# A change to a kernel

A Trainium2 kernel in Tile. Each change is traced through the code before it is run; then its result is given, and at the end why.

## The inputs

From the reference program:

~~~python
D_MODEL = 1024
BATCH = 1
SEQ = 512
DEPTH = 1
MEM_LEN = 256
HEAD_DIM = 64
CHUNK = 128
A_GROUPS = 4
A_WIDTH = D_MODEL // 2
A_GROUP_W = A_WIDTH // A_GROUPS
SWA_HEADS = 4
SWA_KV_HEADS = 2
SWA_WIDTH = SWA_HEADS * HEAD_DIM
SWA_KV_WIDTH = SWA_KV_HEADS * HEAD_DIM
WINDOW = 128
MEM_HEADS = 4
MEM_WIDTH = MEM_HEADS * HEAD_DIM
MIX_WIDTH = A_WIDTH + SWA_WIDTH + MEM_WIDTH
IN_WIDTH = 2 * A_WIDTH + SWA_WIDTH + 2 * SWA_KV_WIDTH + MEM_WIDTH + MIX_WIDTH
N_BUCKETS = 32
MAX_DISTANCE = 128
EPS = 1e-6
NEG = -1e30
CHUNK_2 = 64
Q_BLOCK = 128
N_HEADS = 16
N_KV_HEADS = 4
ROPE_DIM = HEAD_DIM // 4
ROPE_THETA = 500000.0
IDX_HEADS = 8
IDX_DIM = 64
TOPK_MAX = 256
SSD_D_INNER = 2 * D_MODEL
SSD_HEAD_DIM = 64
SSD_HEADS = SSD_D_INNER // SSD_HEAD_DIM
SSD_GROUPS = 4
SSD_STATE = 128
SSD_CONV = 4
SSD_XBC = SSD_D_INNER + 2 * SSD_GROUPS * SSD_STATE
N_EXPERT_GROUPS = 4
EXPERTS_PER_GROUP = 8
EXPERT_TOPK = 2
EXPERT_HIDDEN = 256
Q_W = N_HEADS * HEAD_DIM
IN_PROJ_W = sum(SPLITS)
def setup_inputs(seed=0):
    out = dict(first_inputs(seed))
    for name, value in second_inputs(seed + 1).items():
        if name != "x":
            out[name + "_2"] = value
    return out
def setup_inputs(seed=0):
    import zlib
    import numpy as np
    out = dict(_drawn_inputs(seed))
    spreads = {}
    factors = {'mem_norm_g': 4.134,
     'v_norm_b': 4.674,
     'attn_sinks': 4.891,
     'attn_norm_2': 2.69,
     'q_norm_2': 8.0,
     'k_norm_2': 7.108,
     'idx_k_norm_2': 5.445,
     'conv_b_2': 2.752,
     'ssd_norm_2': 3.827,
     'ffn_norm_2': 2.819,
     'b_route_group_2': 4.547,
     'b_route_expert_2': 5.974,
     'd_skip_2': 2.997}
    for name, (base, spread) in spreads.items():
        noise = np.random.default_rng([zlib.crc32(name.encode()), seed]).standard_normal(out[name].shape)
        drawn = base * np.exp(spread * noise) if base else spread * noise
        out[name] = __import__('jax').numpy.asarray(drawn.astype(out[name].dtype))
    for name, factor in factors.items():
        out[name] = (out[name] * factor).astype(out[name].dtype)
    return out
~~~

## The kernel

This version passes the check below. Parts that the changes do not touch are left out, as marked.

~~~python
from contextlib import ExitStack
from itertools import chain
import numpy as np
import concourse.bass as bass
import concourse.tile as tile
from concourse import mybir
from concourse._compat import with_exitstack
F32 = mybir.dt.float32
F32R = mybir.dt.float32r
BF16 = mybir.dt.bfloat16
I32 = mybir.dt.int32
U32 = mybir.dt.uint32
# ... lines 13 to 16 left out
P = 128
T = 512
NT = 4
# ... lines 20 to 22 left out
def run(gen):
    for _ in gen:
        pass
# ... lines 26 to 34 left out
class Ker:
# ... lines 36 to 46 left out
    def banks(self, mm, aux, acc=1):
# ... lines 48 to 51 left out
        self.ps = self.pss.enter_context(self.tc.tile_pool(name=self.nm("ps"), bufs=2, space=PSUM, reuse_waits="tile"))
    def nm(self, s):
        self.n += 1
        return f"{s}_{self.n}"
    def tb(self, dt=F32):
        t = self.big.tile([P, 1024], dt, tag="tb", name=self.nm("tb"), bufs=self.ntb)
# ... lines 58 to 79 left out
    def pmm(self):
        t = self.ps.tile([P, 512], F32, tag="mm", name=self.nm("pmm"), bufs=self.nb[0])
        return t
    def paux(self):
        self.na4 += 1
        if self.aux4 and self.na4 % 4 == 0:
            return self.pacc()
        return self.ps.tile([P, 512], F32, tag="aux", name=self.nm("paux"), bufs=self.nb[1])
    def pacc(self):
        t = self.ps.tile([P, 512], F32, tag="acc", name=self.nm("pacc"), bufs=self.nb[2])
# ... lines 90 to 99 left out
        on = self.const.tile([P, 2], BF16, name="on16")
# ... lines 101 to 111 left out
        self.ident = self.cst[:, 0:128]
# ... lines 113 to 115 left out
        self.iota1 = self.cst[:, 385:449]
# ... lines 117 to 122 left out
    def rows(self, name, pool, eng=None):
        src = self.a[name]
# ... lines 125 to 131 left out
    def rv(self, name):
        o, n, first = RV[name]
        return (self.rvt1 if first else self.rvt)[:, o:o + n]
    def wsplit(self, raw, pool_lo=False, dve_hi=False, wp=None, later=None):
        nc = self.nc
        wp, nw, tag = wp or (self.wp, self.nw, "")
        hi = wp.tile([P, 1024], F32R, tag="whi" + tag, name=self.nm("whi"), bufs=nw)
        nc.vector.tensor_copy(hi, raw) if dve_hi else nc.scalar.copy(hi, raw)
        lo = wp.tile([P, 1024], F32R, tag="wlo" + tag, name=self.nm("wlo"), bufs=nw)
# ... lines 141 to 146 left out
    def wload(self, key):
        raw = self.tb()
        src = self.a[key[0]]
# ... lines 150 to 171 left out
    def gemm_t(self, units, xh, xl, kts, done, cols=2, n=T):
# ... lines 173 to 176 left out
        for u, ks in zip(units, kts):
            hi, lo = self.wget(*u)
            w = 1024 // len(ks)
            for i, k in enumerate(ks):
                first, last = m == 0, m == nk - 1
# ... lines 182 to 191 left out
    def gemm_t2(self, us, xh, xl, dones):
        nc = self.nc
        ps = [[self.pmm(), self.pmm()] for _ in us]
        for j in range(2):
            ws = [self.wget(*u[j]) for u in us]
# ... lines 197 to 209 left out
    def gemm_th(self, us, xh, xl, done):
        nc = self.nc
        ps = [[self.pmm(), self.pmm()] for _ in us]
        ws = [[self.wget(*x, hold=True) for x in u] for u in us]
# ... lines 214 to 230 left out
    def gemm_rh(self, us, xh, xl, dones):
        nc = self.nc
        ps = [[self.pmm(), self.pmm()] for _ in us]
        ws = [[self.wget(*u[j], hold=True) for u in us] for j in range(2)]
# ... lines 235 to 251 left out
    def gemm_r2(self, us, xh, xl, dones, before=None):
        nc = self.nc
        ps = [[self.pmm(), self.pmm()] for _ in us]
        for j in range(2):
            ws = [self.wget(*u[j]) for u in us]
# ... lines 257 to 271 left out
    def gemm_r(self, units, xh, xl, done, nt=NT):
# ... lines 273 to 292 left out
        return self.tc.manual_schedule(engines=e | {nc.gpsimd.engine} if pool else e) if self.man else ExitStack()
    def split(self, src, g=None, hi=None, lo=None):
# ... lines 295 to 305 left out
    def rms_col(self, ssq, nt, n, eps=EPS, t0=0):
        nc = self.nc
        pc = self.paux()
# ... lines 309 to 325 left out
    def acc_sq(self, acc, src, first, eng=None):
# ... lines 327 to 391 left out
    def rel_bias(self):
# ... lines 393 to 397 left out
        oh = self.t2()[:nb, :384]
# ... lines 399 to 408 left out
        src = bass.AP(tensor=scr.tensor, offset=scr.offset + 127, ap=[[4 * 384 - 1, P], [384, 4], [1, 256]])
# ... lines 410 to 442 left out
    def block1(self):
# ... lines 444 to 468 left out
            def f(pr):
                for t in range(NT):
                    nc.scalar.activation(av[t][:, g * 256:(g + 1) * 256], pr[t], AF.Copy, scale=rcs[0][:, t:t + 1])
# ... lines 472 to 516 left out
            def f(ps):
                qs = [self.t2() for _ in range(2)]
                for q, p in zip(qs, ps):
                    nc.vector.tensor_tensor(q, p, rb, op=ALU.mult)
                for q in qs:
                    for j in range(2):
                        out.append(self.q_stack(q[j * 64:j * 64 + 64], j))
# ... lines 524 to 547 left out
        nc.gpsimd.tensor_tensor(g4(wtri), g4(wsp), self.tri.unsqueeze(1).to_broadcast([P, 4, P]), op=ALU.mult)
# ... lines 549 to 557 left out
        def logits(u):
# ... lines 559 to 564 left out
            for i in range(2):
# ... lines 566 to 575 left out
                hs = slice(2 * i, 2 * i + 2)
# ... lines 577 to 585 left out
            nm = self.sm([P, 4], "anm")
            nc.vector.tensor_scalar(nm, mx, -1.0, None, op0=ALU.mult)
            st[u] = [L3, wk, mx, nm]
        def expo(u):
            L3, wk, mx, nm = st[u]
# ... lines 591 to 593 left out
            if u[0] == 0:
                es = self.sm([P, 4], "aes")
# ... lines 596 to 642 left out
            def f(ps):
                us = [self.t2() for _ in range(2)]
                for u, p in zip(us, ps):
                    nc.vector.tensor_tensor(u, p, rb, op=ALU.mult)
                ss = []
                for c in range(2):
                    gi = 2 * g + c
                    pm = self.paux()
                    for t in range(NT):
                        nc.tensor.matmul(pm[:, t * P:(t + 1) * P], vc[t][:, gi * P:(gi + 1) * P],
                                         wtri[:, gi * P:(gi + 1) * P], start=True, stop=True)
                    s = self.t2()
                    nc.vector.tensor_tensor(g4(s), g4(pm), bsp[:, gi:gi + 1].to_broadcast([P, 4, P]), op=ALU.add)
                    ss.append(s)
                self.gelu2(us)
                for u, s in zip(us, ss):
                    nc.vector.scalar_tensor_tensor(s, s, 0.5, u, op0=ALU.mult, op1=ALU.mult)
                    ya.append(s)
# ... lines 661 to 663 left out
            def f(ps):
                zs = self.silu_from(ps, rbh)
                for c, z in enumerate(zs):
                    k = 2 * g + c
                    y = ya[k] if k < 4 else (ob if k < 6 else oc)[:, (k % 2) * 512:(k % 2 + 1) * 512]
                    nc.gpsimd.tensor_tensor(z, z, y, op=ALU.mult)
                for z in zs:
                    h, l = self.split(z)
                    yh.append(h)
                    yl.append(l)
            return f
        z = [self.gemm_t(u1(7 + g), hh, hl, KK, z_done(g)) for g in range(4)]
        units = [(0, n) for n in range(NT)] + [(1, n) for n in range(NT)]
# ... lines 677 to 684 left out
        for k in range(8):
            if k % 2 == 0:
                xt = self.tL() if k < 6 else self.t4()
# ... lines 688 to 693 left out
            def f(ps, ts=slice(0, T)):
                for c in range(2):
                    k = 2 * g + c
                    nc.vector.tensor_copy(os_[k][:, ts], ps[c][:, ts])
                    if g == 3 and ts.start == 0:
                        osq.append(self.t2())
                    self.acc_sq(osq[max(k - 5, 0)][:, ts], ps[c][:, ts], k in (0, 6, 7))
# ... lines 701 to 705 left out
        for h, _ in enumerate(self.gemm_th([uo(2), uo(3)], yh, yl, lambda g, p, ts: o_done(2 + g)(p, ts))):
# ... lines 707 to 748 left out
    def block2(self, hh, hl, ssq):
# ... lines 750 to 759 left out
            def f(pr):
                for t in range(NT):
                    nc.scalar.activation(dst(t), pr[t], AF.Copy, scale=r["c"][:, t:t + 1])
# ... lines 763 to 780 left out
            def f(ps):
                t_ = self.t2()
                nc.vector.tensor_tensor(t_, ps[0], rbh, op=ALU.mult)
                nc.scalar.activation(t_, t_, AF.Tanh)
                nc.scalar.dma_start(self.gd[i], t_)
# ... lines 786 to 967 left out
        units = [(kv, c, b) for kv in range(4) for c in range(2) for b in range(NT)]
        pr = prep_all()
# ... lines 970 to 979 left out
    def ssd_prep(self):
        nc, tc = self.nc, self.tc
        dtr = self.misc[:, :, 72:104]
        big = lambda n: self.c2.tile([P, NT, 32], F32, name=n)
# ... lines 984 to 1005 left out
        nw = 24 * 5
# ... lines 1007 to 1020 left out
        pr = self.paux()
# ... lines 1022 to 1056 left out
            def f(ps):
                if i == 0:
                    d["xs"], d["y"] = self.t8(), self.t8()
                self.conv_silu(ps, (4 * g + 2 * i, 4 * g + 2 * i + 1), (d["xs"][:, 2 * i], d["xs"][:, 2 * i + 1]), rb)
                for j in (2 * i, 2 * i + 1):
                    nc.scalar.activation(d["y"][:, j], d["xs"][:, j], AF.Copy, scale=self.pv("d_skip", 4 * g + j))
# ... lines 1063 to 1065 left out
            def f(ps):
                self.silu_from(ps, rbh, d["z"][2 * i:2 * i + 2])
# ... lines 1068 to 1073 left out
    def ssd_chain(self, g, need):
# ... lines 1075 to 1077 left out
        hs = slice(8 * g, 8 * g + 8)
# ... lines 1079 to 1082 left out
        def s0(c):
# ... lines 1084 to 1096 left out
            pc = self.paux()
# ... lines 1098 to 1104 left out
            if c < NT - 1:
                bt = s["bt"] = self.ms([P, P], "bt")
                nc.scalar.copy(bt, pc[:, P:2 * P])
                xe = s["xe"] = self.t2()
# ... lines 1109 to 1120 left out
        def s2(c):
# ... lines 1122 to 1124 left out
            py = self.pacc()
# ... lines 1126 to 1156 left out
        pr = self.bcast_rows(r, NT)
# ... lines 1158 to 1170 left out
            def f(ps):
                for i in range(2):
                    m = self.mB[2 * c + i]
                    if g == 0:
                        nc.scalar.copy(m, ps[i])
                    else:
                        nc.vector.tensor_tensor(m, ps[i], m, op=ALU.add)
                if then:
                    then(c)
# ... lines 1180 to 1208 left out
            def f(ps):
                for t_, p in zip(ma[2 * g:2 * g + 2], ps):
                    nc.vector.scalar_tensor_tensor(t_, t_, 1.0, p, op0=ALU.add, op1=ALU.mult)
# ... lines 1212 to 1222 left out
        for _ in range(4):
# ... lines 1224 to 1239 left out
    def block2c(self, mh, ml):
        nc, a, pool = self.nc, self.a, self.p4
        wr = pool.tile([P, 8, 36], F32, name="wr")
        nc.scalar.dma_start(wr, a["wroute"])
        grow = self.rows("ffn_row", pool)
        for k in range(8):
            nc.gpsimd.tensor_scalar(wr[:, k], wr[:, k], self.pv("ffn_g", k), None, op0=ALU.mult)
        self.hth = [self.tb(F32R) for _ in range(4)]
        self.htl = [self.tb(F32R) for _ in range(4)]
        self.ssq3 = [pool.tile([P, T], F32, name="ssq3")]
# ... lines 1250 to 1255 left out
        def done(g, ps, ts=slice(0, T)):
# ... lines 1257 to 1266 left out
        def logits(g, t0, n, ks=None):
            for k in ks or (2 * g, 2 * g + 1):
                for t in range(t0, t0 + n):
                    nc.tensor.matmul(pl[:, t * 36:(t + 1) * 36], xs[k][:, t * P:(t + 1) * P], wr[:, k],
                                     start=(k == 0 and t == 0), stop=(k == 7), skip_group_check=True)
        def rows(g, t0, n):
            for k in (2 * g, 2 * g + 1):
# ... lines 1274 to 1276 left out
                nc.scalar.copy(self.acc[:, t0:t0 + n, ks], v(pt))
                hf = self.t2()[:, :n * P]
                nc.vector.tensor_tensor(v(hf), v(pt), grow[:, ks].unsqueeze(1).to_broadcast([P, n, P]), op=ALU.mult)
                c = k % 2 * 512 + t0 * P
                c = slice(c, c + n * P)
                nc.scalar.copy(self.hth[k // 2][:, c], hf)
# ... lines 1283 to 1285 left out
        run(self.gemm_t2([uo(0), uo(1)], mh, ml, [lambda ps: done(0, ps), lambda ps: done(1, ps)]))
# ... lines 1287 to 1295 left out
                rows(2, ts.start // P, 2)
        last = []
        self.route_start()
        gt = self.gemm_th([uo(2), uo(3)], mh, ml, half)
        next(gt)
# ... lines 1301 to 1306 stand in the diff
        ts = slice(256, 512)
        pc = self.rms_sum(self.ssq3[:1], 2, False)
        with self.norm1(True):
            done(3, last, ts)
            hf = self.hf()
            v = lambda x: x.rearrange("p (t d) -> p t d", t=2)
            pts, hs, cs = {}, {}, {}
            for k in (6, 7):
                pts[k] = self.tpose([xs[k][:, t * P:(t + 1) * P] for t in (2, 3)])[:, :256]
                hs[k] = hf[:, k % 2 * 256:k % 2 * 256 + 256]
                cs[k] = slice(k % 2 * 512 + 256, k % 2 * 512 + 512)
                nc.vector.tensor_tensor(v(hs[k]), v(pts[k]), grow[:, k * P:(k + 1) * P].unsqueeze(1).to_broadcast([P, 2, P]),
# ... lines 1319 to 1321 left out
            self.rms_sum(self.ssq3[1:], 2, True, pc)
            logits(3, 2, 2, (7,))
            r = self.route(1, pc)
            next(r)
            for k in (6, 7):
                nc.scalar.copy(self.hth[3][:, cs[k]], hs[k])
                nc.gpsimd.tensor_tensor(self.htl[3][:, cs[k]], hs[k], self.hth[3][:, cs[k]], op=ALU.subtract)
            for k in (6, 7):
                nc.scalar.copy(self.acc[:, 2:4, k * P:(k + 1) * P], v(pts[k]))
            run(r)
            self.route_end()
    def route_start(self):
        pool = self.pa
        tl = lambda n, w, dt=F32: pool.tile([P, NT, w], dt, name=n)
        kp = lambda n, w: self.pa.tile([P, NT, w], F32, name=n)
        self.r = dict(lg=kp("lg", 36), gm=kp("gm", 1), v8=kp("v8", 8), ei=kp("ei", 2), oh=[kp("oh0", 32), kp("oh1", 32)],
                      eq=tl("eq", 4), gi=tl("gi", 1), em=tl("em", 32), i8=tl("i8", 8, U32), mb=tl("mb", 32, BF16),
                      mx=pool.tile([P, 2], F32, name="mx"))
    def rms_sum(self, ssq, t0, last=True, pc=None):
        first = pc is None
        if first:
            pc = self.paux()
        for i, s in enumerate(ssq):
            for t in range(2):
                self.nc.tensor.matmul(pc[:, t:t + 1], s[:, (t0 + t) * P:(t0 + t + 1) * P], self.ones[:, 0:1],
                                      start=(first and i == 0 and t == 0), stop=(last and i == len(ssq) - 1), skip_group_check=True)
        return pc
    def hf(self):
        return self.p4.tile([P, T], F32, tag="hf", name=self.nm("hf"), bufs=1)
    def route(self, h, pc):
# ... lines 1352 to 1354 left out
        lg, gm, v8, ei, eq, gi, em, i8, mb = (self.r[n][:, ts] for n in ("lg", "gm", "v8", "ei", "eq", "gi", "em", "i8", "mb"))
        oh = [o[:, ts] for o in self.r["oh"]]
        c = self.sm([P, 4], "rc")
        nc.vector.tensor_scalar(c[:, :2], pc[:, :2], 1.0 / 1024, EPS, op0=ALU.mult, op1=ALU.add)
# ... lines 1359 to 1366 left out
        nc.vector.tensor_tensor(eq, gl, gm.to_broadcast([P, 2, 4]), op=ALU.is_equal)
        nc.vector.scalar_tensor_tensor(eq, eq, -64.0, iota[:, 0:4].unsqueeze(1).to_broadcast([P, 2, 4]), op0=ALU.mult, op1=ALU.add)
        nc.vector.tensor_reduce(gi, eq, axis=AX.X, op=ALU.min)
        nc.vector.tensor_tensor(eq, eq, gi.to_broadcast([P, 2, 4]), op=ALU.not_equal)
# ... lines 1371 to 1380 left out
        nc.vector.tensor_tensor(mb, oh[0], oh[1], op=ALU.add)
# ... lines 1382 to 1391 left out
        nc.vector.tensor_tensor(self.posm[:, ts], pp[:, :64].rearrange("p (t e) -> p t e", t=2), mb, op=ALU.mult)
        nc.vector.tensor_reduce(self.r["mx"][:, h:h + 1], pp[:, 64:96], axis=AX.X, op=ALU.max)
        r8 = rc[:, :2].unsqueeze(2).to_broadcast([P, 2, 8])
        for i in (4, 5):
            w6 = self.wc[:, ts].rearrange("p t j (b e) -> p t j b e", e=6)[:, :, :, :, i]
            nc.gpsimd.tensor_copy(w6[:, :, 0], r8)
            nc.gpsimd.tensor_tensor(w6[:, :, 1], r8, w6[:, :, 0], op=ALU.subtract)
    def route_end(self):
# ... lines 1400 to 1403 left out
        pt = self.paux()
        for t in range(NT):
            nc.tensor.transpose(pt[:32, t * P:(t + 1) * P], self.posm[:, t], self.ident)
        nc.vector.tensor_copy(self.posT, pt[:32])
    def route_rest(self):
# ... lines 1409 to 1413 left out
        nc.vector.tensor_tensor(ge, r["lg"][:, :, 0:4], r["gm"].to_broadcast([P, NT, 4]), op=ALU.subtract)
# ... lines 1415 to 1425 left out
        tmp, tm2 = (pool.tile([P, 256], F32, tag="th", name=self.nm("th"), bufs=2)[:, :P].rearrange("p (t e) -> p t e", e=32)
                    for _ in range(2))
        wc = self.wc
        for j, o in enumerate((tmp, tm2)):
            nc.vector.tensor_tensor(o, r["oh"][j], w[:, :, j:j + 1].to_broadcast([P, NT, 32]), op=ALU.mult)
        nc.vector.tensor_tensor(tmp, tmp, tm2, op=ALU.add)
        w4 = wc.rearrange("p t j (b e) -> p t j b e", e=6)[:, :, :, :, 0:4]
# ... lines 1433 to 1437 left out
    def route_slots(self):
# ... lines 1439 to 1441 left out
        tmp = self.px.tile([P, 256], F32, tag="th", name=self.nm("th"), bufs=2)[:, :P].rearrange("p (t e) -> p t e", e=32)
        sl = tl("sl", 2)
        for j in range(2):
            nc.vector.tensor_tensor(tmp, r["oh"][j], self.posm, op=ALU.mult)
            nc.vector.tensor_reduce(sl[:, :, j], tmp, axis=AX.X, op=ALU.add)
        kp = lambda n, dt=F32: self.px.tile([P, NT, 2], dt, name=n)
        self.row1, self.has1 = kp("row1", I32), kp("has1")
# ... lines 1449 to 1455 stand in the diff
        nc.vector.tensor_scalar(sl[:, 0:2], sl[:, 0:2], -1.0, 1.0, op0=ALU.mult, op1=ALU.add)
        nc.vector.tensor_scalar(sl[:, 2:4], sl[:, 2:4], 64.0, None, op0=ALU.subtract)
        sf = tl("sf", 2)
        nc.vector.tensor_scalar(sf, sl, 1.0, 1.0, op0=ALU.max, op1=ALU.subtract)
        nc.vector.tensor_scalar(sf[:, 0:2], sf[:, 0:2], -1.0, 223.0, op0=ALU.mult, op1=ALU.add)
        nc.vector.tensor_scalar(sf[:, 2:4], sf[:, 2:4], 224.0, None, op0=ALU.add)
# ... lines 1462 to 1482 stand in the diff
        w = self.pg.tile([P, 4, 4], F32, tag="wcol", name=self.nm("wcol"), bufs=2)
        for i in range(8):
            q, e = divmod(i, 4)
            for h in range(2):
                o = i % 2 * 64 + h * 32
                nc.gpsimd.tensor_copy(w[o:o + 32, i // 2, 0:2], wrow[e * 32:e * 32 + 32, 2 * h + q, e:5:4 - e])
        nc.vector.tensor_scalar(w[:, :, 2], w[:, :, 1], 0.5, None, op0=ALU.mult)
        nc.vector.tensor_tensor(w[:, :, 3], w[:, :, 2], w[:, :, 0], op=ALU.mult)
        for i in range(4):
            self.wcol[4 * b + i] = w[:, i, 1:2], w[:, i, 2:3], w[:, i, 3:4]
        yield
    def slots_t(self, p):
        nc = self.nc
        sel = self.pg.tile([32, P], F32R, tag="sel2", name=self.nm("sel2"), bufs=2)
        nc.gpsimd.tensor_copy(sel.rearrange("p (e s) -> p e s", e=2),
# ... lines 1498 to 1508 stand in the diff
            for d in range(8):
                if h == 0:
                    self.xtile(xe)
# ... lines 1512 to 1518 stand in the diff
                yield
    def gather(self, oh, n, xe):
        nc = self.nc
        w = n * 32
        for d in range(8):
            self.xtile(xe)
            pg = self.paux()
            for t in range(NT):
# ... lines 1527 to 1533 stand in the diff
            yield 1
    def gate_up(self, pg, ws, xe, e, i):
        nc = self.nc
        for j in range(2):
            d = 2 * i + j
            for h, w in enumerate(ws):
                nc.tensor.matmul(pg[h * 64:h * 64 + 64], xe[d][:, e + h], w[:, j * 512:(j + 1) * 512], start=(d == 0), stop=(d == 7))
    def act_t(self, pg, r, rh, n=P):
        nc = self.nc
        th = self.pg.tile([P, 256], F32, tag="th", name=self.nm("th"), bufs=2)[:n]
        nc.scalar.activation(th, pg[:n, :256], AF.Tanh, scale=rh[:n])
        nc.vector.scalar_tensor_tensor(th, th, 1.0, pg[:n, :256], op0=ALU.add, op1=ALU.mult)
        nc.vector.scalar_tensor_tensor(th, pg[:n, 256:], r[:n], th, op0=ALU.mult, op1=ALU.mult)
        yield
        pt = self.paux()
        for k in range(2):
            nc.tensor.transpose(pt[:, k * n:(k + 1) * n], th[:, k * P:(k + 1) * P], self.ident[:n, :n])
        ac = self.pg.tile([P, 2, P], F32, tag="ac", name=self.nm("ac"), bufs=2)
        nc.scalar.copy(ac[:, :, :n], pt[:, :2 * n].rearrange("p (k s) -> p k s", k=2))
        yield ac
    def down(self, py, ws, ac, k):
        nc = self.nc
        for q in range(2):
            for h, w in enumerate(ws):
                nc.tensor.matmul(py[q][h * 64:h * 64 + 64], ac[:, k, h * 64:h * 64 + 64], w[:, q * 512:(q + 1) * 512],
                                 start=(k == 0), stop=(k == 1))
    def ytile(self, dt=F32):
        return self.pg.tile([P, 1024], dt, tag="y", name=self.nm("y"), bufs=self.ny)
    def y_store(self, p, py):
        nc = self.nc
        w = self.wcol[p][2]
        y = self.ytile()
        nc.scalar.activation(y[:, :512], py[0], AF.Copy, scale=w)
        nc.vector.tensor_scalar(y[:, 512:], py[1], w, None, op0=ALU.mult)
        nc.scalar.dma_start(self.y1d[p * P:(p + 1) * P], y)
    def y_fetch(self, t):
# ... lines 1570 to 1588 stand in the diff
        self.ys[p] = list(zip(hs, ls))
    def finish(self):
        nc = self.nc
        pos = {}
        def mm(q, t, ps, first, last):
            po = pos[q, t]
# ... lines 1595 to 1618 stand in the diff
            s = slice(q * 512, (q + 1) * 512)
            for t in range(NT):
                po = self.paux()
                ys = [(self.ohT[p], y) for p in ps for y in self.ys[p][q]]
                for n, (o, y) in enumerate(ys):
                    nc.tensor.matmul(po, o[:, t * P:(t + 1) * P], y, start=(n == 0), stop=(n == len(ys) - 1))
                a = self.acc[:, t, s]
                nc.vector.tensor_tensor(a, po, a, op=ALU.add)
                yield 1
    def mraw(self, src, i=0):
        if i < self.nraw:
            t = self.tb()
        elif i < self.nraw + 2 * self.nw:
            t = self.wp.tile([P, 1024], F32, tag=("whi", "wlo")[i % 2], name=self.nm("wr"), bufs=self.nw)
        else:
            t = self.pr.tile([P, 1024], F32, tag="rx", name=self.nm("rx"), bufs=self.nrx)
        self.nc.sync.dma_start(t, src)
        return t
    def moe_start(self):
        self.units = []
        for p in range(17):
# ... lines 1640 to 1724 stand in the diff
        sh = lambda shape, n: self.pg.tile(shape, F32, tag=n, name=self.nm(n), bufs=1)
        with tc.If(cnt > 32):
            ec = self.const.tile([P, 1], F32, name="ec")
            wb = self.const.tile([P, 1], F32, name="wb")
            nc.vector.memset(ec, 0.0)
            with tc.For_i(0, 32, 1) as e:
                nc.vector.memset(wb, 32.0)
                with tc.For_i(1, 8, 1) as w:
                    sel = sh([P, 32], "sel")
                    nc.vector.tensor_scalar(sel, self.iota[:, :32], ec, None, op0=ALU.is_equal)
                    pe, me = sh([P, NT], "pe"), sh([P, NT], "me")
                    t3 = self.pg.tile([P, 256], F32, tag="th", name=self.nm("th"), bufs=2)[:, :P].rearrange("p (t e) -> p t e", e=32)
                    sb = sel.unsqueeze(1).to_broadcast([P, NT, 32])
                    nc.vector.tensor_tensor(t3, self.posm, sb, op=ALU.mult)
                    nc.vector.tensor_reduce(pe, t3, axis=AX.X, op=ALU.add)
                    nc.vector.tensor_tensor(t3, self.r["oh"][0], self.r["oh"][1], op=ALU.add)
                    nc.vector.tensor_tensor(t3, t3, sb, op=ALU.mult)
# ... lines 1742 to 1751 stand in the diff
                    run(self.gather(oh, 1, xe))
                    we = a["we"][bass.ds(e, 1)].rearrange("e i p n -> (e i) p n")
# ... lines 1754 to 1760 stand in the diff
                        nc.vector.tensor_reduce(rs[i * 32:i * 32 + 32], pc[:32, i * 4:i * 4 + 4].rearrange("p (j e) -> p e j", j=2),
                                                axis=AX.X, op=ALU.add)
                    rh = sh([P, 2], "rh")
                    nc.vector.tensor_scalar(rh[:64], rs[:64], 0.5, None, op0=ALU.mult)
                    pg = self.pmm()
                    for i in range(4):
                        self.gate_up(pg, [self.mraw(we[i])], xe, 0, i)
                    *_, ac = self.act_t(pg, rs[:, 0:1], rh[:, 0:1], 64)
                    py = [self.pmm() for _ in range(2)]
                    for i in range(2):
                        self.down(py, [self.mraw(we[4 + i])], ac, i)
                    o = self.pg.tile([P, 1024], F32, tag="y", name=self.nm("yo"), bufs=self.ny)
                    o = o[:, :512], o[:, 512:]
                    for q in range(2):
                        nc.scalar.activation(o[q][:64], py[q][:64], AF.Copy, scale=rh[:64, 0:1])
# ... lines 1776 to 1781 left out
            for t in range(NT):
                x = self.acc[:, t]
                for j in range(2):
                    y = self.pr.tile([P, 1024], F32, tag="rx", name=self.nm("rx"), bufs=self.nrx)
# ... lines 1786 to 1789 left out
PV, RV = {}, {}
def host(inp):
    f = lambda n: np.ascontiguousarray(np.asarray(inp[n]))
    A = {}
    tt = lambda m: np.ascontiguousarray(m.T.reshape(8, P, -1).transpose(1, 0, 2))
    A["xT"] = tt(f("x")[0])
    A["memT"] = tt(f("mem")[0])
    def units(w, kk=4, cols=256):
# ... lines 1798 to 1802 left out
    A["w1"] = units(np.concatenate([av, sk, sv, sq, mq, au, z], axis=1))
    A["wm"] = units(f("w_mem_kv")[0])
    A["wo1"] = units(f("w_out")[0])
# ... lines 1806 to 1815 left out
    A["w2"] = units(np.concatenate(cols, axis=1))
    A["wg"] = units(np.concatenate([ga, gb], axis=1), 8, P)
    A["wab"] = units(f("w_attn_branch_2")[0])
    A["wsb"] = units(f("w_ssd_branch_2")[0])
    A["wo2"] = units(f("w_out_2")[0])
    wr = np.concatenate([f("w_route_group_2")[0], f("w_route_expert_2")[0]], axis=1)
    A["ffn_row"] = f("ffn_norm_2")
    A["wroute"] = np.ascontiguousarray(wr.reshape(8, P, 36).transpose(1, 0, 2))
    we = np.empty((32, 6, P, 1024), np.float32)
# ... lines 1825 to 1829 left out
    we[:, 4:] = f("w_down_2")[0].reshape(32, 2, P, 1024)
    A["we"] = we
    m = np.concatenate([ik, iw, dt, np.zeros((1024, 24), np.float32)], axis=1)
    A["w2m"] = units(m, 8, P)[0]
    inv = (np.float32(500000.0) ** (-np.arange(8, dtype=np.float32) * np.float32(2.0) / np.float32(16))).astype(np.float32)
    ang = (np.arange(T, dtype=np.float32)[:, None] * inv[None, :]).astype(np.float64)
# ... lines 1836 to 1843 left out
    ok = (dist >= 0) & (dist < 128)
    A["bmask"] = np.where(ok, 0.0, NEG)[None, :].astype(np.float32)
    A["onehot"] = ((b[None, :] == np.arange(32)[:, None]) & ok).astype(np.float32)
# ... lines 1847 to 1851 left out
    def addp(name, v):
        nonlocal off
        PV[name] = off
        m = np.ascontiguousarray(v.reshape(-1, P).T)
# ... lines 1856 to 1868 left out
    def addr(name, v, first=False):
        v = v.reshape(1, -1)
        RV[name] = (sum(r.shape[1] for r in rv[first]), v.shape[1], first)
        rv[first].append(v)
# ... lines 1873 to 1884 left out
    return A
@with_exitstack
def tile_kernel(ctx, tc, aps, out, seq=None):
    k = Ker(ctx, tc, aps, seq)
    k.setup()
# ... lines 1890 to 1900 stand in the diff
    with pool("p1", "right") as k.px:
        k.nt2, k.nt4, k.nL = 32, 2, 3
        st = k.block1()
    with ExitStack() as c2, ExitStack() as cb:
        k.c2 = c2.enter_context(pool("c2", "left"))
# ... lines 1906 to 1909 left out
        k.mB = [pb.tile([P, T], F32, name=f"mB{i}") for i in range(8)]
        k.mm = [pb.tile([P, T], F32, name=f"mm{i}") for i in range(8)]
        with pool("p3", "right") as k.px:
# ... lines 1913 to 1919 left out
            k.pa = ctx.enter_context(pool("pa", "left"))
            k.pr = ctx.enter_context(pool("pr", "left"))
            k.acc = k.pa.tile([P, NT, 1024], F32, name="acc")
            for n, dt in (("wts2", F32), ("slot2", I32)):
                setattr(k, n, k.pa.tile([P, NT, 2], dt, name=n))
            k.posm = k.pa.tile([P, NT, 32], F32, name="posm")
            k.wc = k.pa.tile([P, NT, 2, 48], F32R, name="wc")
            k.posT = k.pa.tile([32, T], F32R, name="posT")
            k.maxc = k.pa.tile([P, 1], I32, name="maxc")
# ... lines 1929 to 1931 left out
    with pool("p5", "right") as k.pg:
        k.px = k.pg
# ... lines 1934 to 1937 left out
def build(arrays, seq=None):
# ... lines 1939 to 1942 left out
    out = nc.dram_tensor("out_0_dram", (T, 1024), F32, kind="ExternalOutput").ap()
# ... lines 1944 to 1946 left out
def kernel(**inputs):
    from concourse.bass_utils import run_bass_kernel_spmd as _run
    arrays = host(inputs)
    _, seq = build(arrays)
    nc, _ = build(arrays, seq)
    r = _run(nc, [{f"in_{n}_dram": v for n, v in arrays.items()}], core_ids=[0])
    return r.results[0]["out_0_dram"].reshape(1, T, 1024)
~~~

## The check

Each version is built for the chip and then run in the instruction-level simulator with its race detector on. The run must end, and the outputs must be finite and agree with the reference within bounds. A version can fail by a data race, a semaphore race, a deadlock, NaN or inf, wrong values, a read of memory that it has not written, or a refusal by the build. The simulator fills memory that was never written with NaN and refuses most reads of bytes that still belong to an earlier tile. Tile gives a tile its slot at its first write; tiles of one tag take their slots in the order in which the code first writes them, while other ready work may be reordered; a deadlock over slots is found when the kernel is built. The race detector takes semaphore waits and drains, with what follows from them, as order. Queue order serves between TensorE's matmuls and transposes, except in the row-tile case below; on another engine it does not order a compute instruction's write after an earlier compute instruction's read, whatever the distance. It also counts as data races, when nothing orders them, two engines on one PSUM bank and 32-partition quadrant, reads included; two matmuls from different row tiles of one tiling mode into one bank and quadrant; and two Pool instructions in which different Q7 cores both read or both write the same 16 partitions, the cores being counted from each operand's start partition. A wait on an engine's compute instruction covers its earlier compute instructions. Most reads of SBUF or PSUM bytes last written under another tensor's name are refused, padding included.

## Change 1, to the kernel above

~~~diff
--- before.py
+++ after.py
@@ -1301,6 +1301,7 @@
         logits(3, 0, 2)
         for _ in self.route(0, self.rms_sum(self.ssq3, 0)):
             pass
+        self.oh0 = self.oh_half(0, 0)
         rows(3, 0, 2)
         run(gt)
         self.moe_start()
@@ -1449,7 +1450,7 @@
         rw, ok = tl("rw", 2), self.has1
         nc.vector.tensor_scalar(ok, sl, 1.0, None, op0=ALU.is_ge)
         nc.vector.scalar_tensor_tensor(ok, sl, 64.0, ok, op0=ALU.is_le, op1=ALU.mult)
-        nc.vector.scalar_tensor_tensor(ok, r["ei"], 24.0, ok, op0=ALU.is_lt, op1=ALU.mult)
+        nc.vector.scalar_tensor_tensor(ok, r["ei"], 16.0, ok, op0=ALU.is_lt, op1=ALU.mult)
         nc.vector.scalar_tensor_tensor(rw, r["ei"], 64.0, sl, op0=ALU.mult, op1=ALU.add)
         nc.vector.scalar_tensor_tensor(rw, rw, -1.0, ok, op0=ALU.add, op1=ALU.mult)
         nc.vector.tensor_copy(self.row1, rw)
@@ -1462,21 +1463,24 @@
         nc.vector.scalar_tensor_tensor(sf, r["ei"], 448.0, sf, op0=ALU.mult, op1=ALU.add)
         nc.vector.tensor_copy(self.slot2, sf)
         nc.vector.scalar_tensor_tensor(self.wts2, sl, 1.0, w, op0=ALU.is_ge, op1=ALU.mult)
+    def oh_half(self, b, h):
+        nc = self.nc
+        o = (self.pg if h else self.pa).tile([P, 2, 256], F32R, tag=f"slot{h}", name=self.nm("oh"), bufs=1)
+        i = self.iota1[:, h * 32:h * 32 + 32].unsqueeze(1).to_broadcast([P, 8, 32])
+        for t in range(2):
+            nc.vector.tensor_tensor(o[:, t].rearrange("p (e s) -> p e s", s=32), i,
+                                    self.posm[:, 2 * h + t, 8 * b:8 * b + 8].unsqueeze(2).to_broadcast([P, 8, 32]),
+                                    op=ALU.is_equal)
+        return o
     def prep(self, b):
         nc = self.nc
-        oh = self.pg.tile([P, NT, 256], F32R, tag="oh", name=self.nm("oh"), bufs=1)
-        for t in range(NT):
-            i = self.iota1[:, t // 2 * 32:t // 2 * 32 + 32]
-            nc.vector.tensor_tensor(oh[:, t].rearrange("p (e s) -> p e s", s=32),
-                                    i.unsqueeze(1).to_broadcast([P, 8, 32]),
-                                    self.posm[:, t, 8 * b:8 * b + 8].unsqueeze(2).to_broadcast([P, 8, 32]),
-                                    op=ALU.is_equal)
+        oh = self.oh_half(b, 0) if b else self.oh0, self.oh_half(b, 1)
         yield oh
         pc = self.paux()
         for q in range(2):
             for t in range(NT):
                 o = 12 * (t // 2 * 2 + q)
-                nc.tensor.matmul(pc[:, o:o + 12], oh[:, t, q * P:(q + 1) * P], self.wc[:, t, :, 12 * b + 6 * q:12 * b + 6 * q + 6],
+                nc.tensor.matmul(pc[:, o:o + 12], oh[t // 2][:, t % 2, q * P:(q + 1) * P], self.wc[:, t, :, 12 * b + 6 * q:12 * b + 6 * q + 6],
                                  start=(t % 2 == 0), stop=(t % 2 == 1))
         wrow = self.pg.tile([P, 4, 6], F32, tag="wrow", name=self.nm("wrow"), bufs=1)
         nc.vector.tensor_reduce(wrow, pc[:, :48].rearrange("p (q j e) -> p q e j", q=4, j=2), axis=AX.X, op=ALU.add)
@@ -1498,11 +1502,15 @@
                               self.ident[:32, 2 * p:2 * p + 2].unsqueeze(2).to_broadcast([32, 2, 64]))
         pt = self.paux()
         nc.tensor.matmul(pt, sel, self.posT, start=True, stop=True)
-        o = self.pg.tile([P, T], F32R, tag="ohT", name=self.nm("ohT"), bufs=self.no)
+        if p % 2 == 0:
+            self.oht = self.pg.tile([P, 2 * T], F32R, tag="ohT", name=self.nm("ohT"), bufs=self.no)
+        o = self.oht[:, p % 2 * T:p % 2 * T + T]
         nc.vector.tensor_scalar(o, pt, self.iotac, None, op0=ALU.is_equal)
         self.ohT[p] = o
     def xtile(self, xe):
-        xe.append(self.pg.tile([P, 8, 64], F32, tag="xe", name=self.nm("xe"), bufs=self.nxe))
+        if len(xe) % 2 == 0:
+            self.xt = self.pg.tile([P, 2, 8, 64], F32, tag="xe", name=self.nm("xe"), bufs=self.nxe)
+        xe.append(self.xt[:, len(xe) % 2])
     def gather_h(self, oh, xe):
         nc = self.nc
         for h in range(2):
@@ -1512,7 +1520,7 @@
                 pg = (self.pmm if d % 2 else self.paux)()[:, :256]
                 for t in (2 * h, 2 * h + 1):
                     for j, src in enumerate((self.hth, self.htl)):
-                        nc.tensor.matmul(pg, src[d // 2][:, d % 2 * 512 + t * P:d % 2 * 512 + (t + 1) * P], oh[:, t],
+                        nc.tensor.matmul(pg, src[d // 2][:, d % 2 * 512 + t * P:d % 2 * 512 + (t + 1) * P], oh[h][:, t % 2],
                                          start=(t % 2 == 0 and j == 0), stop=(t % 2 == 1 and j == 1))
                 (nc.vector.tensor_copy if h and d % 2 else nc.scalar.copy)(
                     xe[d][:, :, h * 32:h * 32 + 32], pg.rearrange("p (e s) -> p e s", s=32))
@@ -1527,7 +1535,7 @@
                 h = t // 2 * w
                 for j, src in enumerate((self.hth, self.htl)):
                     nc.tensor.matmul(pg[:, h:h + w], src[d // 2][:, d % 2 * 512 + t * P:d % 2 * 512 + (t + 1) * P],
-                                     oh[:, t, :w], start=(t % 2 == 0 and j == 0), stop=(t % 2 == 1 and j == 1))
+                                     oh[t // 2][:, t % 2, :w], start=(t % 2 == 0 and j == 0), stop=(t % 2 == 1 and j == 1))
             (nc.scalar.copy if d % 2 else nc.vector.tensor_copy)(
                 xe[d][:, :n].rearrange("p e (h s) -> p h e s", h=2),
                 pg[:, :2 * w].rearrange("p (h e s) -> p h e s", h=2, s=32))
@@ -1570,19 +1578,15 @@
         nc = self.nc
         x = self.acc[:, t]
         for j in range(2):
-            y = self.ytile()
+            y = self.yf[t % 2 * 2 + j]
             nc.gpsimd.indirect_dma_start(out=y, out_offset=None, in_=self.y1d, in_offset=bass.IndirectOffsetOnAxis(
                 ap=self.row1[:, t, j:j + 1], axis=0))
             nc.vector.scalar_tensor_tensor(x, y, self.has1[:, t, j:j + 1], x, op0=ALU.mult, op1=ALU.add)
     def y_split(self, p, py):
         nc = self.nc
         w = self.wcol[p][2]
-        if p < 14:
-            q4 = [self.pg.tile([P, 512], F32R, tag="xe", name=self.nm("yq"), bufs=self.nxe) for _ in range(4)]
-            hs, ls = q4[:2], q4[2:]
-        else:
-            h, l = self.ytile(F32R), self.ytile(F32R)
-            hs, ls = ([x[:, :512], x[:, 512:]] for x in (h, l))
+        h, l = self.ytile(F32R), self.ytile(F32R)
+        hs, ls = ([x[:, :512], x[:, 512:]] for x in (h, l))
         for q in range(2):
             nc.scalar.activation(hs[q], py[q], AF.Copy, scale=w)
             nc.vector.scalar_tensor_tensor(ls[q], py[q], w, hs[q], op0=ALU.mult, op1=ALU.subtract)
@@ -1595,24 +1599,32 @@
             ys = [(self.ohT[p], y) for p in ps for y in self.ys[p][q]]
             for n, (o, y) in enumerate(ys):
                 nc.tensor.matmul(po, o[:, t * P:(t + 1) * P], y, start=(first and n == 0), stop=(last and n == len(ys) - 1))
-        fold = self.fold
-        for q in range(2):
-            for t in range(NT):
-                pos[q, t] = self.pmm() if q else self.paux()
-                if (q, t) in fold:
-                    nc.tensor.matmul(pos[q, t], self.ident, self.acc[:, t, q * 512:(q + 1) * 512], start=True, stop=False)
-                mm(q, t, (14,), (q, t) not in fold, False)
-                yield 1
-        for q in range(2):
+        def early(q, t):
+            pos[q, t] = self.pmm() if q else self.paux()
+            if (q, t) in self.fold:
+                nc.tensor.matmul(pos[q, t], self.ident, self.acc[:, t, q * 512:(q + 1) * 512], start=True, stop=False)
+            mm(q, t, (14,), (q, t) not in self.fold, False)
+        def late(q, t):
             s = slice(q * 512, (q + 1) * 512)
-            for t in range(NT):
-                mm(q, t, (15,), False, True)
-                a = self.acc[:, t, s]
-                if (q, t) in fold:
-                    nc.scalar.copy(a, pos[q, t])
-                else:
-                    nc.vector.tensor_tensor(a, pos[q, t], a, op=ALU.add)
-                nc.sync.dma_start(self.out[t][:, s], a)
+            mm(q, t, (15,), False, True)
+            a = self.acc[:, t, s]
+            if (q, t) in self.fold:
+                nc.scalar.copy(a, pos[q, t])
+            else:
+                nc.vector.tensor_tensor(a, pos[q, t], a, op=ALU.add)
+            nc.sync.dma_start(self.out[t][:, s], a)
+        for t in range(NT):
+            early(0, t)
+        yield 1
+        for t in (0, 1):
+            early(1, t)
+        for t in range(NT):
+            late(0, t)
+        for t in (0, 1):
+            late(1, t)
+        for t in (2, 3):
+            early(1, t)
+            late(1, t)
     def scatter(self, ps):
         nc = self.nc
         for q in range(2):
@@ -1640,85 +1652,103 @@
             self.units += [(e, j) for j in range(4) for e in (2 * p, 2 * p + 1) if p < 16]
             self.units += [(e, j) for j in (4, 5) for e in (2 * p - 2, 2 * p - 1) if p]
         self.mr, self.mf = {}, 0
-        for _ in range(self.nraw + self.nrx):
+        n, m = self.nraw + self.nrx, 2 * self.nw
+        self.first = [*range(self.nraw), *range(self.nraw + m, n + m), *range(self.nraw, self.nraw + m)]
+        self.extra = [("y", self.ny)] * 3 + [("xe", self.nxe)] * 4 + [("ohT", self.no)] * 2
+        self.at = {}
+        for _ in range(n):
             self.moe_fetch()
     def moe_fetch(self):
-        if self.mf < len(self.units):
-            e, i = self.units[self.mf]
-            n = self.nraw + self.nrx + 2 * self.nw
-            first = self.mf < self.nraw + self.nrx
-            k = self.mf % n
-            k = k if k < self.nraw else k + 2 * self.nw if k < self.nraw + self.nrx else k - self.nrx
-            self.mr[e, i] = self.mraw(self.a["we"][e, i], k)
+        u = self.mf
+        if u < len(self.units):
+            e, i = self.units[u]
+            n, m = len(self.first), len(self.extra)
+            if n <= u < n + m:
+                tag, bufs = self.extra[u - n]
+                t = self.pg.tile([P, 1024], F32, tag=tag, name=self.nm("wr"), bufs=bufs)
+                self.nc.sync.dma_start(t, self.a["we"][e, i])
+            else:
+                t = self.mraw(self.a["we"][e, i], self.first[(u if u < n else u - m) % n])
+            self.mr[e, i] = t
+            self.at[e, i] = n <= u < n + m
             self.mf += 1
     def moe(self):
         self.ohT, self.wcol, self.ys = {}, {}, {}
-        for _ in range(2 * self.nw):
+        with self.tc.manual_schedule(engines={self.nc.tensor.engine}):
+            self.moe_body()
+    def moe_body(self):
+        for _ in range(2 * self.nw + len(self.extra)):
             self.moe_fetch()
         pre = self.prep(0)
         oh = next(pre)
         xe, xn = [], []
-        gg = self.gather_h(oh, xe)
-        run(gg)
+        run(self.gather_h(oh, xe))
         self.route_rest()
-        run(pre)
-        at, ac, py = {}, {}, {}
-        work = []
+        at, py = {}, {}
+        gg = iter(())
         def pair(p, j):
-            ws = [self.mr.pop((2 * p + h, j)) for h in range(2)]
-            for _ in range(2):
-                self.moe_fetch()
+            es = [(2 * p + h, j) for h in range(2)]
+            ws = [self.mr.pop(e) for e in es]
+            for e in es:
+                if not self.at[e]:
+                    self.moe_fetch()
             return ws
-        def some(n):
+        def some(gen, n):
             for _ in range(n):
-                while work and next(work[0], 0) == 0:
-                    work.pop(0)
-                if not work:
-                    break
-        one = lambda f: iter([f() or 1])
+                next(gen, None)
         for p in range(17):
+            g, i = divmod(p, 4)
             if p < 16:
-                g, i = divmod(p, 4)
                 if i == 0 and p:
-                    some(100)
                     xe = xn
                 pg = self.pmm()
                 for j in range(4):
                     self.gate_up(pg, pair(p, j), xe, 2 * i, j)
+                if p == 0:
+                    run(pre)
                 at[p] = self.act_t(pg, *self.wcol[p][:2])
                 next(at[p])
                 if p == 1:
                     self.route_slots()
-                if i == 0 and g < 3:
-                    pre = self.prep(g + 1)
-                    oh = next(pre)
-                elif i == 1 and g < 3:
-                    run(pre)
-                    xn = []
-                    work.append(self.gather(oh, 8, xn))
-                if p == 14:
-                    for k in range(12, 16):
-                        self.slots_t(k)
-                if p == 15:
-                    work.append(self.scatter((12, 13)))
+            if p == 16:
+                fin = self.finish()
+                next(fin)
             if p:
-                ac[p - 1] = next(at.pop(p - 1))
-                some(3 if p < 16 else 100)
-                if p == 16:
-                    work.append(self.finish())
+                if p == 1:
+                    ac = next(at.pop(0))
                 py = [self.pmm() for _ in range(2)]
                 for k in range(2):
-                    self.down(py, pair(p - 1, 4 + k), ac[p - 1], k)
-                    if p == 16:
-                        some(2)
-                if p < 13:
+                    self.down(py, pair(p - 1, 4 + k), ac, k)
+                if p < 9:
                     self.y_store(p - 1, py)
                 else:
                     self.y_split(p - 1, py)
-                if p in (13, 14):
-                    for t in range(2):
-                        self.y_fetch(2 * (p - 13) + t)
-        some(100)
+                if p < 16:
+                    ac = next(at.pop(p))
+            if p == 16:
+                run(fin)
+                break
+            if g < 3:
+                if i == 0:
+                    pre = self.prep(g + 1)
+                    oh = next(pre)
+                elif i == 1:
+                    run(pre)
+                else:
+                    if i == 2:
+                        xn = []
+                        gg = self.gather(oh, 8, xn)
+                    some(gg, 4)
+            if p > 7 and i % 2 == 0:
+                for k in (p, p + 1):
+                    self.slots_t(k)
+            if p > 9:
+                run(self.scatter((p - 2,)))
+            if p == 12:
+                self.yf = [self.pg.tile([P, 1024], F32, tag="xe", name=self.nm("yf"), bufs=self.nxe) for _ in range(4)]
+            if p in (12, 13):
+                for t in range(2):
+                    self.y_fetch(2 * (p - 12) + t)
     def moe_more(self):
         nc, a, tc = self.nc, self.a, self.tc
         cnt = nc.values_load(self.maxc[0:1, 0:1], min_val=0, max_val=T)
@@ -1742,10 +1772,10 @@
                     nc.vector.tensor_reduce(me, t3, axis=AX.X, op=ALU.add)
                     nc.vector.scalar_tensor_tensor(pe[:, 0:2], pe[:, 0:2], wb, me[:, 0:2], op0=ALU.add, op1=ALU.mult)
                     nc.vector.scalar_tensor_tensor(pe[:, 2:4], pe[:, 2:4], wb, me[:, 2:4], op0=ALU.subtract, op1=ALU.mult)
-                    oh = self.pg.tile([P, NT, 256], F32R, tag="oh", name=self.nm("oh"), bufs=1)
+                    oh = [(self.pg if h else self.pa).tile([P, 2, 256], F32R, tag=f"slot{h}", name=self.nm("oh"), bufs=1) for h in range(2)]
                     for h in range(2):
                         nc.vector.tensor_tensor(
-                            oh[:, 2 * h:2 * h + 2, 0:32],
+                            oh[h][:, :, 0:32],
                             self.iota1[:, 32 * h:32 * h + 32].unsqueeze(1).to_broadcast([P, 2, 32]),
                             pe[:, 2 * h:2 * h + 2].unsqueeze(2).to_broadcast([P, 2, 32]), op=ALU.is_equal)
                     xe = []
@@ -1754,7 +1784,7 @@
                     pc = self.paux()
                     for t in range(NT):
                         h = t // 2 * 4
-                        nc.tensor.matmul(pc[:32, h:h + 4], oh[:, t, 0:32], self.wc[:, t, :, 4:6],
+                        nc.tensor.matmul(pc[:32, h:h + 4], oh[t // 2][:, t % 2, 0:32], self.wc[:, t, :, 4:6],
                                          start=(t % 2 == 0), stop=(t % 2 == 1))
                     rs = sh([P, 2], "rs")
                     for i in range(2):
@@ -1890,11 +1920,11 @@
     k.out = out.rearrange("(t p) d -> t p d", p=P)
     pool = lambda n, side: tc.tile_pool(name=n, bufs=1, side=side, reuse_waits="tile")
     k.y2d = tc.dram_tile([32 * 448, 1024], F32, name="scr_y2")
-    k.y1d = tc.dram_tile([24 * 64, 1024], F32, name="scr_y1")
+    k.y1d = tc.dram_tile([16 * 64, 1024], F32, name="scr_y1")
     k.nw, k.nrw, k.n8, k.lo_dve, k.ntb, k.nraw = 4, 3, 4, 2, 13, 5
-    k.fold = [(0, 0)]
+    k.fold = [(0, 3), (1, 1)]
     k.pq = None
-    k.nrx, k.ny, k.nxe, k.no = 5, 5, 16, 4
+    k.nrx, k.ny, k.nxe, k.no = 5, 5, 8, 2
     k.man = True
     k.big = ctx.enter_context(pool("big", "left"))
     k.wp = ctx.enter_context(pool("wp", "left"))
~~~

### Trace

1. Hunks in diff order.
 - `block2c`: adds `self.oh0 = self.oh_half(0, 0)` after `route(0, ...)`.
 - `route_slots`: the `has1` limit moves from 24 to 16 experts.
 - `oh_half`/`prep`: one `oh` of [P,4,256] becomes two [P,2,256], tags `slot0` (pool `pa`) and `slot1` (pool `pg`).
 - `slots_t`: `ohT` becomes a pair tile of 2T columns. `xtile`: `xe` becomes a pair tile [P,2,8,64].
 - `gather_h`, `gather`: index `oh[t // 2][:, t % 2]`.
 - `y_fetch` uses `self.yf`; `y_split` always takes two `y` tiles.
 - `finish`: reordered into `early`/`late`. `moe_start`, `moe_fetch`: nine extra weight tiles on tags `y`, `xe`, `ohT`.
 - `moe`: TensorE under `manual_schedule`, new loop body.
 - `moe_more`: split `oh`. Setup: `y1d` 1024 rows, `fold`, `nxe` 8, `no` 2.

2. `oh0`. It reads `self.posm[:, 0:2, 0:8]` and `iota1[:, 0:32]`. `posm[:, ts]` for the first half is written in `route(0, ...)`, which the `for ... pass` loop runs to its end just before. `pa` is open there, since `route_start` takes tiles from it. In `oh = self.oh_half(b, 0) if b else self.oh0, self.oh_half(b, 1)` the conditional binds tighter than the comma, so the result is a pair. The second half reads `posm[:, 2:4]`, written by `route(1, pc)`, completed by `run(r)`. All bytes are written before being read.

3. `slot0` and `slot1`, one buffer each. `prep(1)` rewrites both at the end of p=0. Readers of the first pair are `gather_h` and the `pc` matmuls in `run(pre)`, both coded earlier. `prep(1)`'s pair is read by `run(pre)` at p=1 and `gather` at p=2 and 3; `prep(2)` writes at p=4. `prep(3)` writes at p=8, after the p=6,7 gather. No wait points forward.

4. Space. `xe`: 16 × 2 KiB before, 8 × 4 KiB now. `ohT`: 4 × 2 KiB, then 2 × 4 KiB. `oh` gives 4 KiB back in `pg`, `slot1` takes 2 KiB there and `slot0` 2 KiB in `pa`. In the last phase the sum is equal. `pa` is 2 KiB larger while `p4` is open; that total cannot be formed because the sizes are left out.

5. Weight fetches. n = 5 + 5 = 10, m = 8. `first` is 0..4, 13..17, 5..12, length 18. `moe_start` fetches units 0..9 (five `tb`, five `rx`). `moe_body` fetches 8 + 9 = 17 more: units 10..17 in `whi`/`wlo`, 18..20 in `y`, 21..24 in `xe`, 25 and 26 in `ohT`. The `tb` count is 8 (`hth`, `htl`) + 5 = 13 = `ntb`.
 Popping unit 0 fetches u=27: (27−9)%18 = 0, the same place. Popping 17 fetches 44, place 17. Units 18..26 fetch nothing. Popping 27 fetches 45, place 0. A later pop of k has k+18 units fetched, up to 192. Can a pop miss its key? Units are listed as gates of p, then downs of p−1, and the loop pops in that order; it cannot. The fetch is coded before the matmuls that read the outgoing tile, but it needs only their completion, and they do not need it.

6. `xe`, 8 slots. Written in order: units 21..24, then four tiles of `gather_h`, filling 8. The gather at p=2,3 takes the slots of units 21..24, whose last readers are p=2's `gate_up`, coded before `some(gg, 4)`. The gather at p=6,7 takes set 0, read at p=0..3. The gather at p=10,11 takes set 1, read at p=4..7. `yf` at p=12 takes set 2, read at p=8..11. Each set gets 4 + 4 = 8 `next` calls, eight `d` values. With TensorE in code order, does any matmul wait on a slot freed by a later matmul? None here.
 Every `xe[d]` is filled over 8 × 64 before use: both `h` halves by `gather_h`, or the `(h s)` view in `gather`.

7. `ohT`, 2 slots. Units 25, 26 are read at p=2. Pair 8/9 is written at p=8 and 10/11 at p=10. Pair 12/13 at p=12 needs 8/9 free: `scatter((9,))` ran at p=11. Pair 14/15 at p=14 needs 10/11 free: `scatter((11,))` ran at p=13. `finish` reads only 14 and 15.

8. `y`, 5 slots. Units 18..20 take three; `y_store(0)` and `y_store(1)` take the rest. `y_store(2)` at p=3 waits for unit 18, read by the down at p=1. `y_split(8)` at p=9 takes two and `y_split(9)` at p=10 two. `y_split(10)` at p=11 takes the fifth and one that `scatter((8,))` freed at p=10. At p=16 `ys[14]` holds two, `ys[13]` was freed at p=15, and `y_split(15)` gets its two. No cycle.

9. Which pairs go where? `y_store` runs for p<9, pairs 0..7, filling rows 0..1023 of `y1d`, equal to `16 * 64`. `has1` keeps `ei < 16`, pairs 0..7, and `row1` is at most 15·64+63 = 1023, masked to 0 otherwise. Pairs 8..13 go through `scatter((p - 2,))` at p=10..15, pairs 14, 15 through `finish`. Each is counted once.
 `y_fetch(0)`, `(1)` run at p=12 and `(2)`, `(3)` at p=13, after `y_store(7)` at p=8. `yf[0..3]` are overwritten at p=13 after vector reads; these are the same tiles, so Tile orders DMA after read.

10. Activation tiles. `act_t`'s `th` has 2 buffers. At p=1 the order is `th` of 0, `th` of 1, then the `tmp` of `route_slots`, which needs `th` of 0 free. Its transposes are coded after `route_slots`. Could this now lock with TensorE in code order? After p=1's gates the next TensorE work is exactly those transposes, which depend only on p=0's vector work, not on `tmp`. It closes, and only `nc.tensor.engine` is named.
 `wcol` has 2 buffers: the third is written at p=5, after `y_store(3)` at p=4. `run(pre)` for b=0 comes before `act_t` reads `self.wcol[0]`, and `wc` comes from `route` and `route_rest` before it.

11. PSUM in `finish`. `next(fin)` takes four `paux` banks, held until `late(0, t)`. Between them only two `pmm` tiles are taken by the down and `y_split` frees them. Then `early(1, 0)` and `(1, 1)` take `pmm`; the last two are taken one at a time with `late` directly after. The removed version held four `paux` and four `pmm`, so demand falls. Each accumulation has its own tile, first matmul `start=True`: identity for (0,3) and (1,1), the pair-14 product otherwise. `mm(15)` closes with `stop`. The Trainium skill's PSUM page says an opening matmul clears only its own bank and the quadrants written, so open groups do not disturb one another.
 The identity reads `acc[:, 3, 0:512]` after the coded adds of `y_fetch(3)` and `scatter((13,))`; `late` then replaces `acc` by the sum. Values are right.

12. `moe_more`. `oh[h][:, :, 0:32]` writes both t of each half; the readers use `oh[t // 2][:, t % 2, :32]`. The gather starts with `xe = []`, so `xtile` allocates at even lengths. Only expert 0 of each tile is written and read. Operands are SBUF or PSUM on VectorE and ScalarE; no Pool instruction gains a PSUM operand.

13. Weighing. No slot cycle, unwritten read or lost pair was found. The riskiest new access is the sharing of `xe` among weights, gathered inputs and `yf`; it closes because `some(gg, 4)` and the `p == 12` line come after the last `gate_up` reading the outgoing slots. What remains open is 2 KiB more in `pa` during `block2c` and the bank counts, neither printed. The forecast is a pass.

Verdict before the run: it passes the check (chance of passing: 82 in 100).

### Result

The version passed the check. It also gave the right result on a Trainium2 chip.

## Why change 1 passed

A near version deadlocked:

~~~text
DeadlockException: Deadlock detected!
Tile rx_1978_10362 (needed by I-10363, InstDMACopy from kernel.py::1647) is waiting for a slot of tag 'rx' of pool 'pr' (bufs=5); all of that tag's slots are held by rx_1919_10088, rx_1920_10090, rx_1921_10092, rx_1922_10094, rx_1923_10096.
Tile oh_1903_9935 (needed by I-9936, InstTensorTensor from kernel.py::1471) is waiting for a slot of tag 'oh0' of pool 'pa' (bufs=1); all of that tag's slots are held by oh0_9720.
[cut]
~~~

From that version to this one:

~~~diff
--- before.py
+++ after.py
@@ -1466,5 +1466,5 @@
     def oh_half(self, b, h):
         nc = self.nc
-        o = (self.pg if h else self.pa).tile([P, 2, 256], F32R, tag=f"oh{h}", name=self.nm("oh"), bufs=1)
+        o = (self.pg if h else self.pa).tile([P, 2, 256], F32R, tag=f"slot{h}", name=self.nm("oh"), bufs=1)
         i = self.iota1[:, h * 32:h * 32 + 32].unsqueeze(1).to_broadcast([P, 8, 32])
         for t in range(2):
@@ -1579,5 +1579,5 @@
         x = self.acc[:, t]
         for j in range(2):
-            y = self.pg.tile([P, 1024], F32, tag="xe", name=self.nm("yf"), bufs=self.nxe)
+            y = self.yf[t % 2 * 2 + j]
             nc.gpsimd.indirect_dma_start(out=y, out_offset=None, in_=self.y1d, in_offset=bass.IndirectOffsetOnAxis(
                 ap=self.row1[:, t, j:j + 1], axis=0))
@@ -1745,4 +1745,6 @@
             if p > 9:
                 run(self.scatter((p - 2,)))
+            if p == 12:
+                self.yf = [self.pg.tile([P, 1024], F32, tag="xe", name=self.nm("yf"), bufs=self.nxe) for _ in range(4)]
             if p in (12, 13):
                 for t in range(2):
@@ -1771,5 +1773,5 @@
                     nc.vector.scalar_tensor_tensor(pe[:, 0:2], pe[:, 0:2], wb, me[:, 0:2], op0=ALU.add, op1=ALU.mult)
                     nc.vector.scalar_tensor_tensor(pe[:, 2:4], pe[:, 2:4], wb, me[:, 2:4], op0=ALU.subtract, op1=ALU.mult)
-                    oh = [(self.pg if h else self.pa).tile([P, 2, 256], F32R, tag=f"oh{h}", name=self.nm("oh"), bufs=1) for h in range(2)]
+                    oh = [(self.pg if h else self.pa).tile([P, 2, 256], F32R, tag=f"slot{h}", name=self.nm("oh"), bufs=1) for h in range(2)]
                     for h in range(2):
                         nc.vector.tensor_tensor(
~~~

The easiest place to break was the tag of the first one-hot half in pool `pa`. `route_start` already takes a tile there with `kp("oh0", 32)`, a name and no tag. The message shows that this name serves as its tag: tag `oh0` of pool `pa` (bufs=1) is held by `oh0_9720`. The near version's `tag=f"oh{h}"` gives `oh0` for h=0, so `oh_1903_9935`, written by the `is_equal` in `oh_half`, needs that one slot. The holder is `r["oh"][0]`, still read by `route_slots` and `moe_more`, after the `gather_h` that needs the new tile: a cycle.

`tag=f"slot{h}"` breaks it; the printed `pa` tiles include `slot2` but no other `slot0`. The second half is in `pg`, so `oh1` of `pa` was no conflict. The five held `rx` tiles are likely downstream: the weights cannot be consumed while the gather waits. `rx_1919` is numbered after `oh_1903`, which fits the `self.oh0` call before `moe_start`.

The `yf` lines also differ; the part of the message shown names no `xe` tile, and that edit alone was not run. That tiles of one tag in one pool share that tag's slots, here a single one, comes from the message and from Tile's tag sharing.

The trace in hindsight. The forecast was right, but the trace did not test the deciding point. Step 3 follows `slot0` and `slot1` only among their own writers and readers; it does not compare the tag with the names already used in `pa`, such as `oh0` and `oh1` of `route_start`. Recounted, the 18 places, 9 extra tiles, 192 units, row limit 1023 and the `xe`, `ohT` and `y` turns all stand. Steps 4 and 13 left the `pa` growth of 2 KiB and the bank counts open on left-out lines; the passing build settles both as fitting.

To carry over. When a change gives a pool a new tag, compare it with every tag and every untagged tile's name already in that pool, and with how long the holder is still read.
